# A change to a kernel

A Trainium2 kernel in raw Bass. Each change is traced through the code before it is run; then its result is given, and at the end why.

## The inputs

From the reference program:

~~~python
D_MODEL = 1024
BATCH = 1
SEQ = 256
DEPTH = 2
GRID_W = 64
CTX_LEN = 256
HEAD_DIM = 64
N_BRANCH = 4
BRANCH_W = 256
A_WIDTH = 256
NA_HEADS = 4
NA_WIN_R = 8
NA_WIN_C = 16
GQA_Q_HEADS = 4
GQA_KV_HEADS = 2
GQA_GROUP = GQA_Q_HEADS // GQA_KV_HEADS
Q_BLOCK = 128
ROPE_THETA = 10000.0
RWKV_HEADS = 4
RW = RWKV_HEADS * HEAD_DIM
LORA_W = 64
LORA_A = 64
LORA_G = 128
RW_SHIFT = 3 * RW + LORA_W + LORA_A
D_FF = 2816
NORM_EPS = 1e-6
LN_X_EPS = 64e-5
COLS_A = 3 * A_WIDTH
COLS_NA = 3 * NA_HEADS * HEAD_DIM
COLS_GQA = (GQA_Q_HEADS + 2 * GQA_KV_HEADS) * HEAD_DIM
COLS_RW = RW_SHIFT + LORA_G
D_IN = COLS_A + COLS_NA + COLS_GQA + COLS_RW
kernel_name = 'hybrid_parallel_dit_block'
_drawn_inputs = setup_inputs
def setup_inputs(seed: int = 0) -> dict:
    key = jax.random.key(seed)
    ks = iter(jax.random.split(key, 40))
    L = DEPTH
    D = D_MODEL
    def nrm(shape, scale):
        return jax.random.normal(next(ks), shape, jnp.float32) * scale
    def unif(shape, lo, hi):
        return jax.random.uniform(next(ks), shape, jnp.float32, lo, hi)
    return {
        'x': nrm((BATCH, SEQ, D), 1.0),
        'c': nrm((BATCH, D), 1.0),
        'ctx': nrm((BATCH, CTX_LEN, D), 1.0),
        'c_ctx': nrm((D,), 1.0),
        'ada_w': nrm((L, D, 6 * D), 0.5 * D ** -0.5),
        'ada_b': nrm((L, 6 * D), 0.02),
        'norm_mix_pre': 1.0 + nrm((L, D), 0.02),
        'norm_mix_post': 1.0 + nrm((L, D), 0.02),
        'norm_ffn_pre': 1.0 + nrm((L, D), 0.02),
        'norm_ffn_post': 1.0 + nrm((L, D), 0.02),
        'w_in': nrm((L, D, D_IN), D ** -0.5),
        'conv_a': nrm((L, 3, A_WIDTH), 3 ** -0.5),
        'na_bias': nrm((L, NA_HEADS, 2 * NA_WIN_R - 1, 2 * NA_WIN_C - 1), 0.1),
        'q_norm': 1.0 + nrm((L, HEAD_DIM), 0.02),
        'k_norm': 1.0 + nrm((L, HEAD_DIM), 0.02),
        'rw_mu': unif((L, 2, RW_SHIFT), 0.0, 1.0),
        'rw_w0': unif((L, 2, RW), -6.5, -1.5),
        'rw_w2': nrm((L, 2, LORA_W, RW), 0.1 * LORA_W ** -0.5),
        'rw_a0': nrm((L, 2, RW), 0.1),
        'rw_a2': nrm((L, 2, LORA_A, RW), 0.5 * LORA_A ** -0.5),
        'rw_kk': 0.85 + nrm((L, RW), 0.05),
        'rw_ka': 1.0 + nrm((L, RW), 0.05),
        'rw_rk': nrm((L, RWKV_HEADS, HEAD_DIM), 0.1),
        'rw_g2': nrm((L, LORA_G, RW), LORA_G ** -0.5),
        'rw_ln_w': 1.0 + nrm((L, RW), 0.02),
        'rw_ln_b': nrm((L, RW), 0.02),
        'w_branch': nrm((L, N_BRANCH, BRANCH_W, D), BRANCH_W ** -0.5),
        'w_gate': nrm((L, D, N_BRANCH * D), D ** -0.5),
        'b_gate': nrm((L, N_BRANCH * D), 0.02),
        'w_o': nrm((L, D, D), D ** -0.5),
        'ffn_up': nrm((L, D, 2 * D_FF), D ** -0.5),
        'ffn_conv': nrm((L, 3, 2 * D_FF), 3 ** -0.5),
        'ffn_down': nrm((L, D_FF, D), D_FF ** -0.5),
    }
def setup_inputs(seed=0):
    import zlib
    import numpy as np
    out = dict(_drawn_inputs(seed))
    spreads = {}
    factors = {'norm_mix_pre': 3.723,
     'norm_mix_post': 6.622,
     'norm_ffn_pre': 4.966,
     'norm_ffn_post': 6.781,
     'na_bias': 57.782,
     'q_norm': 33.364,
     'k_norm': 28.719,
     'rw_w2': 57.715,
     'rw_a0': 8.0,
     'rw_kk': 30.665,
     'rw_ka': 4.247,
     'rw_ln_w': 64.0,
     'rw_ln_b': 64.0,
     'b_gate': 8.0}
    for name, (base, spread) in spreads.items():
        noise = np.random.default_rng([zlib.crc32(name.encode()), seed]).standard_normal(out[name].shape)
        drawn = base * np.exp(spread * noise) if base else spread * noise
        out[name] = jnp.asarray(drawn.astype(out[name].dtype))
    for name, factor in factors.items():
        out[name] = (out[name] * factor).astype(out[name].dtype)
    return out
~~~

## The kernel

This version passes the check below. Parts that the changes do not touch are left out, as marked.

~~~python
from contextlib import ExitStack
import numpy as np
import concourse.bass as bass
from concourse import mybir
F32 = mybir.dt.float32
F32R = mybir.dt.float32r
ALU = mybir.AluOpType
ACT = mybir.ActivationFunctionType
AX = mybir.AxisListType.X
P = 128
LAYERS = 2
DM = 1024
KT = DM // P
CTX = 256
LAT = 256
T = CTX + LAT
GRID_W = 64
WIN_R, WIN_C = 8, 16
ZT = 24
DFF = 2816
FT = DFF // P
HD = 64
HEADS = 4
CH = 64
# ... lines 25 to 27 left out
EPS = 1e-6
# ... lines 29 to 37 left out
Z_R, Z_K, Z_V, Z_LORA, Z_G = 16, 18, 20, 22, 23
Z_ORDER = [12, 13, 14, 15] + list(range(12)) + list(range(16, 24))
GATE_EARLY, GATE_ORDER = (0, 1), (2, 0, 1, 3)
# ... lines 41 to 75 left out
RING = 3
SLOT_N = 256
SPLIT = 3
ABREAST = 5
FIRST = 6
FIRST_SLOTS = 4
# ... lines 82 to 87 stand in the diff
    c = np.zeros((P, NCON), np.float32)
    def put(name, a):
        c[:, CON[name]:CON[name] + a.shape[1]] = a
    put("ident", np.eye(P))
    put("ones", np.ones((P, P)))
    put("heads", (p[:, None] // HD == p[None, :] // HD).astype(np.float32))
    sw = np.zeros((P, P))
    ev = np.arange(0, P, 2)
# ... lines 96 to 108 left out
    row, col = (tok // GRID_W).astype(np.float32), (tok % GRID_W).astype(np.float32)
# ... lines 110 to 119 left out
def attention_units(l):
    tiles = range(4) if l == 0 else range(2, 4)
# ... lines 122 to 126 left out
    jobs = []
# ... lines 128 to 146 left out
    before = [("att", 0, i) for i in (4, 10, 16, 22, 28)] + chunks(0) \
        + [("gap", 0, 1)] * 2 + [("gap", 0, 2)] * 2 + [("end", 0, 0)] * 3
    after = [("gap", 1, 0), ("att", 1, 4)] + chunks(1) + [("gap", 1, 1)] * 2 + [("gap", 1, 2)] * 2
    for blocks, points in ((MOD_BEFORE, before), (MOD_AFTER, after)):
        jobs = modulation_jobs(blocks)
# ... lines 152 to 156 left out
FILL = fill_plan()
# ... lines 158 to 171 left out
def job_list():
    jobs = []
    for l in range(LAYERS):
# ... lines 175 to 220 left out
        if l in FUSED:
            jobs += [("sum", l, q) for q in (1, 2, 3, 0)] + FILL.get(("gap", l, 1), []) + FILL.get(("gap", l, 2), [])
        else:
            jobs += [("ss", l, 1)] + FILL.get(("gap", l, 1), [])
# ... lines 225 to 232 stand in the diff
PAIRED = {"LM1", "LM2", "ln", "sx", "sy", "xv", "u0", "ta", "at", "cu", "y1", "y23"}
def bank_plan():
    place, release, needs = {}, {}, {}
# ... lines 236 to 257 left out
def blocks_of(job):
    k, l = job[:2]
    if k == "mod":
        if (l, job[2]) in MOD_FIRST or job[1:] in MOD_GAP:
# ... lines 262 to 266 left out
        return [(("gate", l, job[2] // 2, job[3]), job[2] % 2)]
    if k == "wo":
        return [(("w_o", l, job[2] // 2), job[2] % 2)]
    if k == "up":
# ... lines 271 to 276 stand in the diff
    for job in JOB:
        if job == ("ss", 1, 0):
            for t in Z_ORDER[:SPLIT]:
                slots.setdefault(("w_in", 1, t // 2), len(slots))
        for raw, half in blocks_of(job):
            slots.setdefault(raw, len(slots))
            last_job[raw] = job
            if half is not None:
# ... lines 285 to 287 left out
SLOT, LAST_JOB, HALF, HALF_JOB = streams_of_weights()
HALVES = list(HALF)
def half_plan():
# ... lines 291 to 295 left out
    for m in range(len(HALVES)):
        if m < FIRST:
            k = m
        elif m in extra:
            k = extra[m]
        else:
            k, turn = turn % SPLIT, turn + 1
        slots.append(k)
        olds.append(owner.get(k))
        owner[k] = m
    return slots, olds
# ... lines 307 to 312 stand in the diff
def up_split(l, n):
    u = half_no(("up", l, 0, 0))
# ... lines 315 to 321 stand in the diff
        def sb(name, shape):
            return ctx.enter_context(nc.sbuf_tensor(name, shape, F32))
        def sem(name):
            return ctx.enter_context(nc.semaphore(name))
        con = sb("con", [P, NCON])
        vec = sb("vec", [P, LAYERS * NVEC])
        bm = sb("bm", [P, HEADS, 6, GRID_W])
        ring = sb("ring", [P, RING, KT, SLOT_N])
        cvec = sb("cvec", [P, KT, 2])
        mod = sb("mod", [P, LAYERS, 48, 2])
        amod = sb("amod", [P, 4, 8, 2])
# ... lines 333 to 340 left out
        stat = sb("stat", [P, 3, 4])
        cpad = sb("cpad", [P, KT, STRIP])
        mrow = sb("mrow", [P, 2, SLOT_N])
        ps = ctx.enter_context(nc.psum_tensor("ps", [P, NBANK, 512], F32))
# ... lines 345 to 349 left out
        def at(name, kb, shape, dtype=F32):
            return nc.alloc_sbuf_tensor_at(name, [P] + shape, dtype, offset=base + 1024 * kb)
        X = at("X", 0, [KT, T])
        YB = at("YB", 16, [KT, T])
        Z = at("Z", 32, [ZT, T])
# ... lines 355 to 370 left out
        H2 = at("H2", 100, [2, KT, T], F32R)
        UA = at("UA", 16, [2, 20, T], F32R)
        UB = at("UB", 156, [2, FT - 20, T], F32R)
        CU = at("CU", 96, [2, T])
        F = at("F", 100, [KT, T])
        SQF = at("SQF", 116, [KT, T])
        whi_at = [132, 136, 140, 112, 116, 120, 16, 20, 24]
        wlo_at = [144, 148, 152, 156, 160, 164, 156, 160, 164]
# ... lines 379 to 389 stand in the diff
            o = l * NVEC + VEC[name] + i
            return vec[:, o:o + n]
        Ef = E
        def view(f, o, *dims):
            n = int(np.prod(dims))
# ... lines 395 to 451 left out
        w_used = sem("w_used")
# ... lines 453 to 474 left out
        mm_done = sem("mm_done")
# ... lines 476 to 478 left out
        hi_done = sem("hi_done")
        lo_done = sem("lo_done")
# ... lines 481 to 498 left out
        u_lo = sem("u_lo")
# ... lines 500 to 505 left out
        h_ready = sem("h_ready")
        x_ready = sem("x_ready")
# ... lines 508 to 537 left out
        conv_half = sem("conv_half")
        silu_done = sem("silu_done")
        u_ready = sem("u_ready")
# ... lines 541 to 546 stand in the diff
            return ps[:, k:k + 2, :] if name[0] in PAIRED else ps[:, k, :]
        def even_blocks(v, z):
            if len(v.shape) == 2:
# ... lines 550 to 553 left out
        def filled(eng, name):
            eng.wait_ge(mm_done, done_at(name))
            return bank(name)
        def frees(name):
            return bank_free[RELEASE[name][0]]
        def emptied(eng, name):
            eng.wait_ge(frees(name), RELEASE[name][1])
# ... lines 561 to 584 left out
        def _(sp):
            def ada_first(n):
                o = MOD_FIRST_ORDER.index(n)
                if o >= FIRST_SLOTS:
                    sp.wait_ge(mm_done, done_at(("mod", 0, MOD_FIRST_ORDER[o - FIRST_SLOTS])))
# ... lines 590 to 593 left out
            sp.dma_start(con[:, 0:NCON_EARLY], a["const"][:, 0:NCON_EARLY]).then_inc(const_early, 16)
# ... lines 595 to 607 left out
            for n, name in enumerate(names):
                k, l = name[:2]
                if name == ("up", l, 0, 0):
                    sp.wait_ge(acc_lo, 8 * l + 8)
                    for g in range(4 * l, 4 * l + (4 if l in FUSED else 2)):
                        ada_gap(g)
                if name == ("up", l, 1, 0) and l not in FUSED:
                    for g in (4 * l + 2, 4 * l + 3):
                        sp.wait_ge(mm_done, done_at(("mod",) + MOD_GAP[g - 2]))
# ... lines 617 to 620 left out
                if n == FIRST // 2:
                    sp.dma_start(con[:, NCON_EARLY:NCON], a["const"][:, NCON_EARLY:NCON]).then_inc(const_in, 16)
                if n >= RING:
                    old = names[n - RING]
                    if (old, 0) in HALF:
                        sp.wait_ge(lo_done, max(HALF[(old, x)] for x in range(2) if (old, x) in HALF) + 1)
                    else:
                        sp.wait_ge(mm_done, done_at(LAST_JOB[old]))
                dst = ring[:, n % RING, :, :]
                if k == "ada":
                    src = a["ada_w"][l, :, name[2] * SLOT_N:(name[2] + 1) * SLOT_N]
                elif k == "w_in":
                    src = a["w_in"][l, :, name[2] * SLOT_N:(name[2] + 1) * SLOT_N]
                elif k == "gate":
                    o = name[3] * DM + name[2] * SLOT_N
                    src = a["w_gate"][l, :, o:o + SLOT_N]
                elif k == "w_o":
                    src = a["w_o"][l, :, name[2] * SLOT_N:(name[2] + 1) * SLOT_N]
# ... lines 639 to 649 stand in the diff
            def link(ins):
                links[0] += 1
                ins.then_inc(pool_chain, 1)
                pool.wait_ge(pool_chain, links[0])
            def load_small(l):
                nb = a["na_bias"]
                for h in range(HEADS):
                    for half in range(2):
                        src = bass.AP(nb.tensor,
                                      (l * HEADS + h) * BIAS_N + (5 - half) * BIAS_C + WIN_C - 1 - (GRID_W - 1),
                                      [[1, GRID_W], [BIAS_C, 6], [1, GRID_W]])
                        pool.dma_start(bm[half * HD:(half + 1) * HD, h, :, :], src).then_inc(small_in[l], 16)
            emptied(pool, ("modt", 0, 7))
            load_small(0)
            for l in range(LAYERS):
# ... lines 665 to 669 left out
                pool.wait_ge(h_ready, 16 * l + 8)
# ... lines 671 to 674 left out
                if l:
                    pool.dma_start(xsave[:, :].rearrange("(k p) t -> p k t", p=P), X[:, :, :]).then_inc(x_saved, 16)
# ... lines 677 to 756 left out
                pool.tensor_scalar(siglg[:, c0:c1], siglg[:, c0:c1], 1.0, 0.5, ALU.add, ALU.mult).then_inc(lg_done, 1)
# ... lines 758 to 766 left out
                for n, behind in enumerate(GATE_INPUT_BEHIND):
                    pool.wait_ge(mm_done, done_at((behind[0], l, 1) + behind[1:]))
                    part, k = n // 4, n % 4 * 2
# ... lines 770 to 791 left out
                if l in BRANCH_SPLIT:
                    for i in GATE_ORDER:
                        pool.wait_ge(mm_done, done_at(("br", l, KT - 1, i)))
                        pool.dma_start(X[:, 2 * i:2 * i + 2, c0:c1],
                                       a["xin"][2 * P * i:2 * P * i + 2 * P, c0:c1].rearrange("(k p) t -> p k t", p=P))\
                            .then_inc(x_back[i], 16)
                for j in range(FT):
# ... lines 799 to 808 stand in the diff
            def link(ins):
                links[0] += 1
                ins.then_inc(act_chain, 1)
                act.wait_ge(act_chain, links[0])
            def square(dst, src):
                act.activation(dst, src, ACT.Square).then_inc(sq_ready, 1)
            def norm_root(l, k):
                c0, c1 = cols(l) if k else (0, T)
                s = filled(act, ("ss", l, k))
                act.activation(rt[:, c0:c1], s[:, c0:c1], ACT.Ln, bias=eps[:, 0:1], scale=1.0 / DM)\
                   .then_inc(frees(("ss", l, k)), 1)
                emptied(act, ("ss", l, k))
                act.activation(rs[:, c0:c1], rt[:, c0:c1], ACT.Exp, scale=-0.5).then_inc(root_ready, 1)
            halves = [0]
            def split_until(n):
                while halves[0] < n:
                    m = halves[0]
                    raw, half = HALVES[m]
                    kn = FT % KT if raw[0] == "down" and raw[3] == 2 else KT
                    act.wait_ge(w_in_slot[SLOT[raw] % RING], 16 * (SLOT[raw] // RING + 1))
# ... lines 829 to 841 stand in the diff
                    if job[0] == "mod":
                        s = filled(act, job)
                        n = MOD_NO[job[1:]]
# ... lines 845 to 847 left out
                        act.activation(mrow[:, n % 2, :], s[:, 0:SLOT_N], ACT.Copy).then_inc(frees(job), 1)
            rows = [None, None]
            def norm_finish(l, k, src, dst):
# ... lines 851 to 853 left out
                ss = streams(l) if k else (0, 1)
                c0, c1 = cols(l) if k else (0, T)
                for i in range(KT + 1):
                    if i < KT:
                        act.wait_ge(h_half, 8 * no + i + 1)
                        for s in ss:
                            v = src[:, i, 256 * s:256 * s + 256]
                            ins = act.activation(v, v, ACT.Identity, bias=mod[:, l, shift + i, s:s + 1],
                                                 scale=amod[:, k, i, s:s + 1])
                        ins.then_inc(h_full, 1)
                    if i:
                        act.wait_ge(h_full, 8 * no + i)
                        act.activation(dst[:, 0, i - 1, c0:c1], src[:, i - 1, c0:c1], ACT.Copy).then_inc(h_hi, 1)
# ... lines 867 to 883 left out
            def first_high(i):
                act.wait_ge(h_full, i + 1)
                act.activation(HR[:, 0, i, :], Z[:, i, :], ACT.Copy).then_inc(h_hi, 1)
# ... lines 887 to 895 left out
            for l in range(LAYERS):
# ... lines 897 to 932 left out
                def shift_copy(d, n):
                    i, step = SHIFTS[n], 1 if d == 0 else -1
                    emptied(act, ("z", l, Z_R + i))
                    dst = [zr[d][:, 0, :], zr[d][:, 1, :], zk[d][:, 0, :], zk[d][:, 1, :],
                           vT[d][:, 0, :], vT[d][:, 1, :], lora[d]][i]
                    s0 = c0 // 256 if i < 2 else 0
                    src = Z[:, Z_R + i, :].rearrange("p (s t) -> p s t", s=2)[:, s0:, ::step]
                    act.activation(dst.rearrange("p (s t) -> p s t", s=2)[:, s0:], src, ACT.Copy,
                                   scale=omu[:, 7 * d + i:7 * d + i + 1]).then_inc(shift_half, 1)
# ... lines 942 to 953 left out
                def low_rank(d, p):
# ... lines 955 to 961 left out
                    act.activation(ksc[d][:, p, :], aa[d][:, p, :], ACT.Identity, bias=oka[:, p:p + 1],
                                   scale=hka[:, p:p + 1]).then_inc(kscale_done, 1)
# ... lines 964 to 1193 left out
                if l in FUSED:
# ... lines 1195 to 1197 left out
                    for j in range(KT):
# ... lines 1199 to 1207 left out
                        for x in streams(l):
                            ins = act.activation(OB[:, j, 256 * x:256 * x + 256], s[:, 256 * x:256 * x + 256], ACT.Copy,
                                                 scale=amod[:, 1, j, x:x + 1])
# ... lines 1211 to 1227 left out
                    for i in range(KT):
                        act.wait_ge(h_half, 8 * no + i + 1)
                        for x in streams(l):
                            v = OB[:, i, 256 * x:256 * x + 256]
                            ins = act.activation(v, v, ACT.Identity, bias=mod[:, l, 24 + i, x:x + 1],
                                                 scale=amod[:, 2, i, x:x + 1])
                        ins.then_inc(h_full, 1)
                        act.wait_ge(h_full, 8 * no + i + 1)
                        act.activation(H2[:, 0, i, c0:c1], OB[:, i, c0:c1], ACT.Copy).then_inc(h_hi, 1)
# ... lines 1237 to 1239 left out
                else:
                    act.preload_act_table_set(ROOT_TABLE)
                    for j in range(KT):
# ... lines 1243 to 1246 left out
                        act.activation(OB[:, j, c0:c1], s[:, c0:c1], ACT.Copy).then_inc(frees(("wo", l, j)), 1)
# ... lines 1248 to 1250 left out
                    for i in range(KT):
                        act.wait_ge(x_ready, 16 * l + i + 1)
# ... lines 1253 to 1256 left out
                def product_hi(j):
                    act.wait_ge(u_ready, l * FT + j + 1)
                    act.activation(hidden(0, j)[:, c0:c1], CU[:, j % 2, c0:c1], ACT.Copy).then_inc(u_hi, 1)
                for j in range(FT):
                    for g in range(2):
                        s = filled(act, ("up", l, j, g))
                        split_until(up_split(l, 2 * j + g))
                        if g == 0:
                            if j >= 2:
                                act.wait_ge(u_lo, l * FT + j - 1)
                            dst = CU[:, j % 2, c0:c1]
                        else:
                            dst = (rs, rt)[j % 2][:, c0:c1]
                        act.activation(dst, s[:, c0:c1], ACT.Copy, scale=vc(l, "ffn_conv", 44 + 22 * g + j))\
                           .then_inc(conv_half, 1)
                    if j:
# ... lines 1273 to 1280 stand in the diff
                    if j < KT - 1:
                        split_until(half_no(("down", l, j)) + 6)
                    square(SQF[:, j, c0:c1], s[:, c0:c1])
                    act.activation(F[:, j, c0:c1], s[:, c0:c1], ACT.Copy).then_inc(frees(("down", l, j)), 1)
                norm_root(l, 3)
                fill(("end", l, 0))
        @block.vector
        def _(dve):
# ... lines 1289 to 1294 left out
            def split_until(n):
                while halves[0] < n:
                    m = halves[0]
# ... lines 1298 to 1305 stand in the diff
                for job in FILL.get(point, []):
                    if job[0] == "modt":
                        _, l, n = job
                        s = filled(dve, job)
                        b = vc(l, "ada_b", 2 * n, 2).unsqueeze(2).to_broadcast([P, 2, 2])
                        dve.tensor_tensor(mod[:, l, 2 * n:2 * n + 2, :], s[:, 0:4].rearrange("p (a s) -> p a s", a=2),
                                          b, ALU.add).then_inc(frees(job), 1)
            def gains(l, ks):
# ... lines 1314 to 1316 left out
                for k in ks:
                    m, g = ((8, "mix_pre"), (16, "mix_post"), (32, "ffn_pre"), (40, "ffn_post"))[k]
                    gb = vc(l, g, 0, 8).unsqueeze(2).to_broadcast([P, 8, 2])
                    if k % 2 == 0:
                        ins = dve.scalar_tensor_tensor(amod[:, k, :, :], mod[:, l, m:m + 8, :], 1.0, gb,
                                                       ALU.add, ALU.mult)
                    else:
                        ins = dve.tensor_tensor(amod[:, k, :, :], mod[:, l, m:m + 8, :], gb, ALU.mult)
# ... lines 1325 to 1328 left out
            def norm_apply(l, k, src, tmp, dst):
                c0, c1 = cols(l) if k else (0, T)
                def low(i):
                    dve.wait_ge(h_hi, 8 * (2 * l + k // 2) + i + 1)
                    dve.tensor_tensor(dst[:, 1, i, c0:c1], tmp[:, i, c0:c1], dst[:, 0, i, c0:c1].bitcast(F32),
                                      ALU.subtract).then_inc(h_ready, 1)
# ... lines 1335 to 1340 left out
            def over_rms(l, k, src, tmp, i):
                c0, c1 = cols(l) if k else (0, T)
                dve.wait_ge(root_ready, norm_no(l, k) + 1)
                dve.tensor_tensor(tmp[:, i, c0:c1], src[:, i, c0:c1], rs[:, c0:c1], ALU.mult).then_inc(h_half, 1)
            def residual(l, k, O):
                c0, c1 = cols(l)
                dve.wait_ge(root_ready, norm_no(l, k) + 1)
                for i in range(KT + 1):
                    if i < KT:
                        dve.tensor_tensor(O[:, i, c0:c1], O[:, i, c0:c1], rs[:, c0:c1], ALU.mult).then_inc(scaled, 1)
                    if i:
                        dve.wait_ge(scaled, 8 * (2 * l + k // 2) + i)
                        for s in streams(l):
                            x = X[:, i - 1, 256 * s:256 * s + 256]
                            ins = dve.scalar_tensor_tensor(x, O[:, i - 1, 256 * s:256 * s + 256],
# ... lines 1356 to 1380 left out
            for l in range(LAYERS):
# ... lines 1382 to 1568 left out
                for d in range(2):
# ... lines 1570 to 1668 left out
                    for p in range(2):
                        if d == 1:
                            s = filled(dve, ("y1", l, d, p))
                            emptied(dve, ("y23", l, 0, p))
                            for y in range(2):
                                v = YB[side(y), 6 + p, c0:T].rearrange("p (s t) -> p s t", t=256)
                                ins = dve.tensor_tensor(v, v, out_time(s[side(y), y, c0:T]), ALU.add)
# ... lines 1676 to 1712 left out
                for J in range(4):
                    for i in GATE_ORDER:
                        if (J, i) == MEAN_AT:
                            centred()
                        for j in (2 * J, 2 * J + 1):
# ... lines 1718 to 1726 left out
                            dst = o if i == GATE_ORDER[0] else gt
# ... lines 1728 to 1753 left out
                if l in FUSED:
                    f = FUSED.index(l)
                    gains(l, (1,))
                    for j in range(KT):
# ... lines 1758 to 1769 left out
                        if j:
                            dve.wait_ge(p2_ready, 8 * f + j + 1)
                            ins = dve.tensor_tensor(SQB[:, 6, c0:c1], SQB[:, 6, c0:c1], p2, ALU.add)
# ... lines 1773 to 1781 left out
                    part = lambda q: filled(dve, ("sum", l, q))[:, c0:c1]
# ... lines 1783 to 1822 left out
                else:
# ... lines 1824 to 1833 left out
                    dve.wait_ge(x_ready, 16 * l + 8)
# ... lines 1835 to 1837 left out
                def product_lo(j):
                    dve.wait_ge(u_hi, l * FT + j + 1)
                    dve.tensor_tensor(hidden(1, j)[:, c0:c1], CU[:, j % 2, c0:c1],
                                      hidden(0, j)[:, c0:c1].bitcast(F32), ALU.subtract).then_inc(u_lo, 1)
                for j in range(FT):
                    for g in range(2):
                        split_until(up_split(l, 2 * j + g - 1))
                        dve.wait_ge(conv_half, 2 * (FT * l + j) + g + 1)
# ... lines 1846 to 1848 left out
                        link(dve.scalar_tensor_tensor(o[:, :, 1:256], s[:, :, 0:255], vc(l, "ffn_conv", 22 * g + j),
                                                      o[:, :, 1:256], ALU.mult, ALU.add))
                        dve.scalar_tensor_tensor(o[:, :, 0:255], s[:, :, 1:256], vc(l, "ffn_conv", 88 + 22 * g + j),
# ... lines 1852 to 1858 stand in the diff
                        sum_square(3, SQF, j)
                for j in range(KT):
                    emptied(dve, ("down", l, j))
                residual(l, 3, F)
                fill(("end", l, 0))
                dve.wait_ge(x_ready, 16 * l + 16)
        @block.tensor
        def _(pe):
            def job(name, ahead=0):
                g = JOB[name]
                assert g == count[0] + ahead, (name, g, count[0])
                for k, n in sorted(NEEDS[name]):
                    pe.wait_ge(bank_free[k], n)
                return bank(name)
            count = [0]
            def done(ins):
                count[0] += 1
                ins.then_inc(mm_done, 1)
            def weights(name):
                n = SLOT[name]
                pe.wait_ge(w_in_slot[n % RING], 16 * (n // RING + 1))
# ... lines 1880 to 1889 left out
            def halves(name):
                for raw in blocks_of(name):
                    m = HALF[raw]
                    pe.wait_ge(lo_done, m + 1)
                    yield whi[HALF_SLOT[m]], wlo[HALF_SLOT[m]]
            def project(name, part, c0, c1, kn=KT, made=None):
                o = job(name)
                k = 0
                for hi, lo in halves(name):
                    for i in range(min(KT, kn - k)):
                        if made:
                            pe.wait_ge(made[0], made[1] + k + 1)
                        pe.matmul(o[:, c0:c1], hi[:, i, :], part(0, k), start=(k == 0), stop=False)
                        pe.matmul(o[:, c0:c1], hi[:, i, :], part(1, k), start=False, stop=False)
                        last = pe.matmul(o[:, c0:c1], lo[:, i, :], part(0, k), start=False, stop=(k == kn - 1))
                        k += 1
                    if k < kn:
                        last.then_inc(w_used, 1)
                done(last)
            def project_first(names, part, cs, made, idle):
                outs = [job(name, n) for n, name in enumerate(names)]
                tiles = []
                for name in names:
                    tiles += halves(name)
                for _ in range(idle):
                    pe.matmul(outs[0][:, 0:256], K("ones"), con[:, 0:256], start=True, stop=True)
                order = [(k, n) for k in range(ABREAST) for n in range(len(names))]
                order += [(k, n) for n in range(len(names)) for k in range(ABREAST, KT)]
                for k, n in order:
                    c0, c1 = cs[n]
                    o, (hi, lo) = outs[n][:, c0:c1], tiles[n]
                    if n == 0:
                        pe.wait_ge(made[0], made[1] + k + 1)
                    pe.matmul(o, hi[:, k, :], part(0, k)[:, c0:c1], start=(k == 0), stop=False)
                    pe.matmul(o, hi[:, k, :], part(1, k)[:, c0:c1], start=False, stop=False)
# ... lines 1925 to 1930 stand in the diff
                        continue
                    if name[0] == "mod":
                        if name[1:] in MOD_FIRST:
                            n = MOD_FIRST_ORDER.index(name[2])
                            pe.wait_ge(ada_in[n % FIRST_SLOTS], 16 * (n // FIRST_SLOTS + 1))
                            w = ada[:, n % FIRST_SLOTS, :, :]
                        elif name[1:] in MOD_GAP:
# ... lines 1938 to 1947 left out
                    else:
# ... lines 1949 to 1951 left out
                        row = mrow[:, MOD_NO[name[1:]] % 2, :]
# ... lines 1953 to 1956 left out
            def first_products():
                names = [("z", 0, t) for t in Z_ORDER[:FIRST]]
                sum_squares(0, 0, YB)
                outs = [job(name, JOB[name] - count[0]) for name in names]
                tiles, ready = [], [0]
                def steps(ns, ks):
                    for n in ns:
                        while len(tiles) <= n:
                            tiles.append(next(halves(names[len(tiles)])))
                        hi, lo = tiles[n]
                        o = outs[n]
                        for k in ks:
                            if k >= ready[0]:
                                pe.wait_ge(h_ready, k + 1)
# ... lines 1971 to 1987 left out
            for l in range(LAYERS):
# ... lines 1989 to 2028 left out
                def low_rank(d, p):
# ... lines 2030 to 2032 left out
                    outs = [job((k, l, d, p), n) for n, k in enumerate(("wl", "al"))]
# ... lines 2034 to 2081 left out
                for d in range(2):
# ... lines 2083 to 2235 left out
                    for p in range(2):
                        o = job(("y23", l, d, p))
                        for c in range(NCH // 2 * l, NCH):
                            b, x = c // 2, c % 2
                            at_b = b if d == 0 else 2 * (b // 2) + 1 - b % 2
                            dst = slice(CH * at_b, CH * at_b + CH)
# ... lines 2242 to 2255 left out
                for J in range(4):
                    for i in GATE_ORDER:
# ... lines 2258 to 2269 left out
                        for j in (2 * J, 2 * J + 1) if l in BRANCH_SPLIT else ():
# ... lines 2271 to 2274 left out
                            half = slice(P * (j % 2), P * (j % 2) + P)
# ... lines 2276 to 2301 left out
                if l in FUSED:
# ... lines 2303 to 2315 left out
                    done(pe.matmul(o, K("ones"), XX[:, 0, c0:c1], start=True, stop=True))
                else:
                    sum_squares(l, 1, SQB)
                fill(("gap", l, 1))
                if l not in FUSED:
# ... lines 2321 to 2331 stand in the diff
                sum_squares(l, 3, SQF)
                fill(("end", l, 0))
IN_NAMES = ["const", "vecs", "cs", "xin", "w2a2", "g2", "na_bias", "ada_w", "w_in", "w_branch", "w_gate", "w_o",
            "ffn_up", "ffn_down"]
def kernel(x, c, ctx, c_ctx, ada_w, ada_b, norm_mix_pre, norm_mix_post, norm_ffn_pre, norm_ffn_post,
           w_in, conv_a, na_bias, q_norm, k_norm, rw_mu, rw_w0, rw_w2, rw_a0, rw_a2, rw_kk, rw_ka, rw_rk,
           rw_g2, rw_ln_w, rw_ln_b, w_branch, w_gate, b_gate, w_o, ffn_up, ffn_conv, ffn_down):
# ... lines 2339 to 2350 left out
    order = np.arange(ZT * P)
    q0 = Z_GQ * P
    order[q0:q0 + 256] = q0 + np.concatenate([np.arange(64) + 64 * h for h in (0, 2, 1, 3)])
    arrays = dict(
# ... lines 2355 to 2357 left out
        w2a2=np.concatenate([np.asarray(rw_w2), np.asarray(rw_a2)], axis=2).transpose(0, 2, 1, 3),
        g2=rw_g2, na_bias=na_bias, ada_w=ada_w, w_in=np.asarray(w_in)[:, :, order],
        w_branch=np.asarray(w_branch).reshape(LAYERS, DM, DM), w_gate=w_gate, w_o=w_o, ffn_up=ffn_up,
        ffn_down=ffn_down)
    nc = bacc.Bacc("TRN2", target_bir_lowering=False, num_devices=1, dynamic_dma_scratch_size=2048)
    ins, aps = {}, {}
    for n in IN_NAMES:
# ... lines 2365 to 2371 stand in the diff
~~~

## The check

Each version is built for the chip and then run in the instruction-level simulator with its race detector on. The run must end, and the outputs must be finite and agree with the reference within bounds. A version can fail by a data race, a semaphore race, a deadlock, NaN or inf, wrong values, a read of memory that it has not written, or a refusal by the build. The simulator fills memory that was never written with NaN and refuses most reads of bytes that still belong to an earlier tile.

## Change 1, to the kernel above

~~~diff
--- before.py
+++ after.py
@@ -82,6 +82,10 @@
 FUSED = (0,)
 FUSED_WIDTH = 5
 BRANCH_SPLIT = (0,)
+WIDE = 512
+K_PAIRS = FT // 2
+LAST_PAIRS = 3
+TURN_AT, ROW_AT = (3, 4, 5, 6), (8, 9)
 NBANK = 8
 def constants():
     p = np.arange(P)
@@ -225,8 +229,14 @@
             jobs += [("ss", l, 2)] + FILL.get(("gap", l, 2), [])
         for j in range(FT):
             jobs += [("up", l, j, 0), ("up", l, j, 1)]
-        jobs += [("down", l, j) for j in range(8)]
-        jobs += [("ss", l, 3)] + FILL.get(("end", l, 0), [])
+            if l == LAYERS - 1:
+                jobs += [("xt", n) for n, at in enumerate(TURN_AT) if at == j]
+                jobs += [("row", n) for n, at in enumerate(ROW_AT) if at == j]
+        if l == LAYERS - 1:
+            jobs += [("out", h, b) for h in range(2) for b in range(2)]
+        else:
+            jobs += [("down", l, j) for j in range(8)]
+            jobs += [("ss", l, 3)] + FILL.get(("end", l, 0), [])
     return {name: g for g, name in enumerate(jobs)}
 JOB = job_list()
 MOD_NO = {job[1:]: n for n, job in enumerate(j for j in JOB if j[0] == "mod")}
@@ -271,6 +281,8 @@
         return [(("up", l, job[2] // 2, job[3]), job[2] % 2)]
     if k == "down":
         return [(("down", l, job[2], q), 0) for q in range(3)]
+    if k == "out" and job[2] == 1:
+        return [(("out", job[1], n // 2), n % 2) for n in range(K_PAIRS)]
     return []
 def streams_of_weights():
     slots, last_job, halves, half_job = {}, {}, {}, []
@@ -307,6 +319,8 @@
 HALF_SLOT, HALF_OLD = half_plan()
 def half_no(job):
     return HALF[blocks_of(job)[0]]
+def first_down(l):
+    return half_no(("down", l, 0) if l < LAYERS - 1 else ("out", 0, 1))
 def fused_split(l, j):
     ahead = half_no(("wo", l, j)) + 1 + SPLIT
     return ahead if j < 4 else half_no(("up", l, 0, 0)) + 2 * (j - 4) + 1
@@ -315,7 +329,7 @@
     ahead = u + n + 1 + SPLIT
     if l in FUSED:
         ahead = max(ahead, u + FUSED_WIDTH + 1)
-    return min(ahead, half_no(("down", l, 0)) + SPLIT)
+    return min(ahead, first_down(l) + SPLIT)
 def build(nc, a, out):
     ctx = ExitStack()
     with ctx:
@@ -379,11 +393,23 @@
         whi = [at(f"whi{n}", whi_at[n], [KT, P], F32R) for n in range(FIRST + SPLIT)]
         wlo = [at(f"wlo{n}", wlo_at[n], [KT, P], F32R) for n in range(FIRST + SPLIT)]
         XX = at("XX", 168, [2, T])
+        DIAG = at("DIAG", 164, [KT, P])
+        ROW = at("ROW", 168, [2, WIDE])
+        OM = at("OM", 100, [2, 2, WIDE])
+        OSQ = at("OSQ", 116, [WIDE])
         ada = at("ada", 48, [FIRST_SLOTS, KT, SLOT_N])
         gapbuf = [at(f"gapbuf{n}", (32, 40, 112, 120)[n], [KT, SLOT_N]) for n in range(4)]
         w2a2 = at("w2a2", 126, [2, 256])
         def hidden(part, j):
             return UA[:, part, (j + 6) % 20, :] if j < 20 else UB[:, part, j - 20, :]
+        def ring_half(raw, half, kn=KT):
+            w = ring[:, SLOT[raw] % RING, :, :]
+            if raw[0] == "out":
+                flat = w.rearrange("p k n -> p (k n)")[:, KT * P * half:KT * P * half + KT * P]
+                return flat.rearrange("p (k n) -> p k n", n=P)
+            return w[:, 0:kn, P * half:P * half + P]
+        def wide(w, x):
+            return w[:, 4 * x:4 * x + 4, :].rearrange("p a n -> p (a n)")
         def K(name, n=P):
             return con[:, CON[name]:CON[name] + n]
         def vc(l, name, i=0, n=1):
@@ -541,6 +567,15 @@
         act_chain = sem("act_chain")
         dve_chain = sem("dve_chain")
         pool_chain = sem("pool_chain")
+        turned = sem("turned")
+        diag_made = sem("diag_made")
+        row_made = sem("row_made")
+        out_sq = sem("out_sq")
+        out_log = sem("out_log")
+        out_root = sem("out_root")
+        out_bias = sem("out_bias")
+        out_scaled = sem("out_scaled")
+        out_made = sem("out_made")
         stored = sem("stored")
         def bank(name):
             k = PLACE[name]
@@ -639,11 +674,20 @@
                 elif k == "up":
                     o = name[3] * DFF + name[2] * SLOT_N
                     src = a["ffn_up"][l, :, o:o + SLOT_N]
+                elif k == "out":
+                    k0, k1 = 4 * name[2], min(4 * name[2] + 4, FT)
+                    src = a["ffn_down"][LAYERS - 1, k0 * P:k1 * P, name[1] * WIDE:(name[1] + 1) * WIDE]
+                    dst = dst.rearrange("p k n -> p (k n)")[:, 0:(k1 - k0) * WIDE].rearrange("p (k n) -> p k n", n=WIDE)
                 else:
                     k0, k1 = 8 * name[3], min(8 * name[3] + 8, FT)
                     src = a["ffn_down"][l, k0 * P:k1 * P, name[2] * P:(name[2] + 1) * P]
                     dst = ring[:, n % RING, 0:k1 - k0, 0:P]
                 sp.dma_start(dst, src.rearrange("(k p) n -> p k n", p=P)).then_inc(w_in_slot[n % RING], 16)
+            for b in range(2):
+                for h in range(2):
+                    sp.wait_ge(out_made, 2 * b + h + 1)
+                    sp.dma_start(out[P * b:P * b + P, WIDE * h:WIDE * h + WIDE], OM[:, b, h, :]).then_inc(stored, 16)
+            sp.wait_ge(stored, 16 * 4)
         @block.gpsimd
         def _(pool):
             links = [0]
@@ -799,10 +843,6 @@
                     pool.wait_ge(silu_done, l * FT + j + 1)
                     u = CU[:, j % 2, c0:c1]
                     pool.tensor_tensor(u, u, (rs, rt)[j % 2][:, c0:c1], ALU.mult).then_inc(u_ready, 1)
-            for i in range(KT):
-                pool.wait_ge(x_ready, 24 + i + 1)
-                pool.dma_start(out[i * P:(i + 1) * P, :], X[:, i, CTX:T]).then_inc(stored, 16)
-            pool.wait_ge(stored, 16 * KT)
         @block.scalar
         def _(act):
             links = [0]
@@ -829,13 +869,14 @@
                     if HALF_SLOT[m] >= FIRST:
                         act.wait_ge(mm_done, done_at(("br", raw[1], KT - 1, GATE_ORDER[3])))
                     elif m >= FIRST:
-                        old = HALVES[HALF_OLD[m]][0]
+                        old, was = HALVES[HALF_OLD[m]]
                         if old[0] == "down" and old[3] < 2:
                             act.wait_ge(w_used, 2 * (KT * old[1] + old[2]) + old[3] + 1)
+                        elif old[0] == "out" and 2 * old[2] + was < K_PAIRS - 1:
+                            act.wait_ge(w_used, 2 * KT + (K_PAIRS - 1) * old[1] + 2 * old[2] + was + 1)
                         else:
                             act.wait_ge(mm_done, done_at(HALF_JOB[HALF_OLD[m]]))
-                    act.activation(whi[HALF_SLOT[m]][:, 0:kn, :],
-                                   ring[:, SLOT[raw] % RING, 0:kn, P * half:P * half + P], ACT.Copy).then_inc(hi_done, 1)
+                    act.activation(whi[HALF_SLOT[m]][:, 0:kn, :], ring_half(raw, half, kn), ACT.Copy).then_inc(hi_done, 1)
                     halves[0] += 1
             def fill(point, part=slice(None)):
                 for job in [job for job in FILL.get(point, []) if job[0] == "mod"][part]:
@@ -1273,8 +1314,37 @@
                         product_hi(j - 1)
                     emptied(act, ("up", l, j, 1))
                     act.activation(dst, dst, ACT.Silu).then_inc(silu_done, 1)
+                    if l == LAYERS - 1 and j - 1 in TURN_AT:
+                        n = TURN_AT.index(j - 1)
+                        s = filled(act, ("xt", n)).rearrange("p (i t) -> p i t", i=2)
+                        act.activation(X[:, 2 * n:2 * n + 2, 0:CTX], s, ACT.Copy).then_inc(frees(("xt", n)), 1)
+                    if l == LAYERS - 1 and j - 1 in ROW_AT:
+                        n = ROW_AT.index(j - 1)
+                        s = filled(act, ("row", n))
+                        act.activation(ROW[:, n, :], s, ACT.Copy).then_inc(frees(("row", n)), 1)
                 product_hi(FT - 1)
                 act.preload_act_table_set(ROOT_TABLE)
+                if l == LAYERS - 1:
+                    def out_square(h, b):
+                        s = filled(act, ("out", h, b))
+                        if 2 * h + b:
+                            act.wait_ge(out_sq, 2 * h + b)
+                        act.activation(OSQ[:, :], s, ACT.Square, accum_out=stat[:, 0, 2 * b + h:2 * b + h + 1]).then_inc(out_sq, 1)
+                    first = first_down(l)
+                    split_until(first + K_PAIRS + SPLIT + 1)
+                    out_square(0, 0)
+                    out_square(0, 1)
+                    split_until(first + 2 * K_PAIRS)
+                    for b in range(2):
+                        out_square(1, b)
+                        act.wait_ge(out_bias, b + 1)
+                        act.wait_ge(out_sq, 3 + b)
+                        act.activation(stat[:, 1, 2 + b:3 + b], stat[:, 0, 2 * b + 1:2 * b + 2], ACT.Ln,
+                                       bias=stat[:, 1, b:b + 1], scale=1.0 / DM).then_inc(out_log, 1)
+                        act.wait_ge(out_log, b + 1)
+                        act.activation(stat[:, 2, b:b + 1], stat[:, 1, 2 + b:3 + b], ACT.Exp, scale=-0.5)\
+                           .then_inc(out_root, 1)
+                    continue
                 for j in range(KT):
                     split_until(half_no(("down", l, j)) + (5 if j < KT - 1 else 3))
                     s = filled(act, ("down", l, j))
@@ -1298,8 +1368,7 @@
                     raw, half = HALVES[m]
                     kn = FT % KT if raw[0] == "down" and raw[3] == 2 else KT
                     dve.wait_ge(hi_done, m + 1)
-                    dve.tensor_tensor(wlo[HALF_SLOT[m]][:, 0:kn, :],
-                                      ring[:, SLOT[raw] % RING, 0:kn, P * half:P * half + P],
+                    dve.tensor_tensor(wlo[HALF_SLOT[m]][:, 0:kn, :], ring_half(raw, half, kn),
                                       whi[HALF_SLOT[m]][:, 0:kn, :].bitcast(F32), ALU.subtract).then_inc(lo_done, 1)
                     halves[0] += 1
             def fill(point):
@@ -1852,7 +1921,33 @@
                                                  o[:, :, 0:255], ALU.mult, ALU.add).then_inc(frees(("up", l, j, g)), 1)
                     if j:
                         product_lo(j - 1)
+                    if l == LAYERS - 1 and j < KT:
+                        dve.tensor_scalar(DIAG[:, j, :], K("ident"), amod[:, 3, j, 1:2], None, ALU.mult).then_inc(diag_made, 1)
                 product_lo(FT - 1)
+                if l == LAYERS - 1:
+                    def out_scale(h, b):
+                        s = filled(dve, ("out", h, b))
+                        emptied(dve, ("row", h))
+                        dve.wait_ge(out_sq, 2 * h + b + 1)
+                        dve.tensor_tensor(OM[:, b, h, :], s, ROW[:, h, :], ALU.mult).then_inc(out_scaled, 1)
+                    first = first_down(l)
+                    split_until(first + K_PAIRS + SPLIT)
+                    for b in range(2):
+                        out_scale(0, b)
+                        dve.tensor_scalar(stat[:, 1, b:b + 1], stat[:, 0, 2 * b:2 * b + 1], 1.0 / DM, EPS,
+                                          ALU.mult, ALU.add).then_inc(out_bias, 1)
+                    split_until(first + 2 * K_PAIRS)
+                    for n in range(KT // 2):
+                        emptied(dve, ("xt", n))
+                    for b in range(2):
+                        out_scale(1, b)
+                        dve.wait_ge(out_scaled, 3 + b)
+                        dve.wait_ge(out_root, b + 1)
+                        for h in range(2):
+                            o = OM[:, b, h, :].rearrange("p (i n) -> p i n", n=P)
+                            x = X[:, 4 * h:4 * h + 4, P * b:P * b + P]
+                            dve.scalar_tensor_tensor(o, o, stat[:, 2, b:b + 1], x, ALU.mult, ALU.add).then_inc(out_made, 1)
+                    continue
                 for j in range(KT):
                     split_until(half_no(("down", l, 0)) + min(3 * j + 6, 3 * KT))
                     if 0 < j < KT - 1:
@@ -1925,6 +2020,44 @@
                     last = pe.matmul(o, lo[:, k, :], part(0, k)[:, c0:c1], start=False, stop=(k == KT - 1))
                     if k == KT - 1:
                         done(last)
+            def turn_x(j):
+                for n in [n for n, at in enumerate(TURN_AT) if at == j]:
+                    o = job(("xt", n))
+                    pe.wait_ge(x_ready, 24)
+                    for i in range(2):
+                        for b in range(2):
+                            last = pe.transpose(o[:, CTX * i + P * b:CTX * i + P * b + P],
+                                                X[:, 2 * n + i, CTX + P * b:CTX + P * b + P], K("ident"))
+                    done(last)
+                for n in [n for n, at in enumerate(ROW_AT) if at == j]:
+                    o = job(("row", n))
+                    for i in range(4):
+                        pe.wait_ge(diag_made, 4 * n + i + 1)
+                        last = pe.matmul(o[:, P * i:P * i + P], K("ones"), DIAG[:, 4 * n + i, :], start=True, stop=True)
+                    done(last)
+            def project_tokens(l):
+                for h in range(2):
+                    outs = [job(("out", h, b), b) for b in range(2)]
+                    tiles = []
+                    together = K_PAIRS - LAST_PAIRS * h
+                    order = [(n, x, b) for n in range(together) for x in range(2) for b in range(2)]
+                    order += [(n, x, b) for b in range(2) for n in range(together, K_PAIRS) for x in range(2)]
+                    for n, x, b in order:
+                        if n == len(tiles):
+                            m = half_no(("out", h, 1)) + n
+                            pe.wait_ge(lo_done, m + 1)
+                            tiles.append((whi[HALF_SLOT[m]], wlo[HALF_SLOT[m]]))
+                        k, (hi, lo) = 2 * n + x, tiles[n]
+                        if h == 0 and b == 0:
+                            pe.wait_ge(u_lo, FT * l + k + 1)
+                        u = [hidden(part, k)[:, CTX + P * b:CTX + P * b + P] for part in range(2)]
+                        pe.matmul(outs[b], u[0], wide(hi, x), start=(k == 0), stop=False)
+                        pe.matmul(outs[b], u[0], wide(lo, x), start=False, stop=False)
+                        last = pe.matmul(outs[b], u[1], wide(hi, x), start=False, stop=(k == FT - 1))
+                        if k == FT - 1:
+                            done(last)
+                        elif x and b:
+                            last.then_inc(w_used, 1)
             def fill(point, kind=None):
                 for name in FILL.get(point, []):
                     if kind not in (None, name[0]):
@@ -2321,11 +2454,17 @@
                     sum_squares(l, 2, SQB)
                 fill(("gap", l, 2))
                 ups = [("up", l, j, g) for j in range(FT) for g in range(2)]
-                wide = FUSED_WIDTH if l in FUSED else SPLIT
-                project_first(ups[:wide], lambda x, k: H2[:, x, k, :], [(c0, c1)] * wide, (h_ready, 16 * l + 8),
+                wide_ups = FUSED_WIDTH if l in FUSED else SPLIT
+                project_first(ups[:wide_ups], lambda x, k: H2[:, x, k, :], [(c0, c1)] * wide_ups, (h_ready, 16 * l + 8),
                               IDLE["up"])
-                for name in ups[wide:]:
-                    project(name, lambda x, k: H2[:, x, k, c0:c1], c0, c1)
+                for n, name in enumerate(ups):
+                    if n >= wide_ups:
+                        project(name, lambda x, k: H2[:, x, k, c0:c1], c0, c1)
+                    if l == LAYERS - 1 and name[3] == 1:
+                        turn_x(name[2])
+                if l == LAYERS - 1:
+                    project_tokens(l)
+                    continue
                 for j in range(KT):
                     project(("down", l, j), lambda x, k: hidden(x, k)[:, c0:c1], c0, c1, FT,
                             made=None if j else (u_lo, FT * l))
@@ -2365,7 +2504,7 @@
         v = np.ascontiguousarray(np.asarray(arrays[n]))
         ins["in_" + n] = v
         aps[n] = nc.dram_tensor("in_" + n, v.shape, mybir.dt.from_np(v.dtype), kind="ExternalInput").ap()
-    out = nc.dram_tensor("out", (DM, LAT), F32, kind="ExternalOutput").ap()
+    out = nc.dram_tensor("out", (LAT, DM), F32, kind="ExternalOutput").ap()
     build(nc, aps, out)
     r = run_bass_kernel_spmd(nc, [ins], core_ids=[0])
-    return np.ascontiguousarray(r.results[0]["out"].T)[None]
+    return np.ascontiguousarray(r.results[0]["out"])[None]
~~~

### Trace

1. The hunks, in order.
 - Constants: WIDE 512, K_PAIRS 11, LAST_PAIRS 3, TURN_AT, ROW_AT.
 - `job_list`: adds `xt`, `row`, `out` jobs in layer 1; drops its `down` and `ss 3`.
 - `blocks_of`, `first_down`, `up_split`: 11 weight halves per `out` h.
 - Buffers DIAG (164 KB), ROW (168), OM (100), OSQ (116); helpers `ring_half`, `wide`.
 - Nine new semaphores.
 - SP: `out` weight loads and four stores. Pool: old stores removed.
 - ACT: new slot-reuse wait, X and ROW evacuation, squares, Ln, Exp.
 - DVE: DIAG, scaling, final add.
 - PE: `turn_x`, `project_tokens`, `wide` renamed to `wide_ups`.
 - DRAM output becomes (256, 1024).

2. Weight layout. A ring slot has 8*256 = 2048 words per partition. An `out` block loads four k-tiles of 512 words, exactly 2048; block 5 has k0=20, k1=22, so 1024 words. `ring_half` takes words 1024*half to +1024. For n=10 the raw block is 5, half 0, so only loaded words are read. `wide(w, x)` takes rows 4x..4x+3 of 128, one k-tile of 512 columns, and `k = 2*n + x` matches. `raw[3]` is tested only after `raw[0] == "down"`, so the three-entry names do not index out of range.

3. Ring reuse. SP waits for `lo_done` of the larger half present of name n-3; for a single-half block the `if (old, x) in HALF` filter serves. `lo_done` follows `hi_done`, so both readers are finished.

4. Is the `w_used` count right? Layer 0 `down`: `project` increments after two of three halves, 8 times, giving 16 = `2 * KT`. Each `out` h increments on `x and b` except where k=21: n=0..9, ten, equal to `K_PAIRS - 1`. For old (h, n) ACT waits 16+10h+n+1. First: n=0, h=0 gives 17. Last used: half first+21 (h=1, n=10) replaces n=7, value 34. For n=10 of h=0 the wait is `mm_done` of the half's job. The count closes.

5. Does the split form a cycle? ACT runs to first+14 before `out_square(0, 0)`. Half first+14 replaces h=1 n=0 and waits for `w_used` 27. PE reaches that with `lo_done` for first+11, and DVE has split through first+13 before its first `out_scale`. So PE can advance, ACT finishes, and both squares run. ACT then goes to first+21; first+17 needs PE to use n=3, whose low half first+14 DVE makes after `out_scale(0, 1)`. That needs only squares already issued. In h=1, pairs 8, 9, 10 remain together for both b, three pairs in three slots, and no later half replaces them. No cycle.

6. Job order and banks. PE issues `up(j,1)`, then `turn_x(j)`, as the job list does; TURN_AT starts at 3, beyond the three jobs of `project_first`. ACT evacuates xt n at j = TURN_AT[n]+1, after the next pair of up jobs, so the bank is held over two more jobs. `job(("out", h, b), b)` has ahead 0 and 1, and b=0 completes first for both h.
 The four out banks are never released. If (1,0) were placed on (0,0)'s bank PE would stop. The placing lines are left out; there are eight banks and these are the final four jobs, so nothing printed forces sharing.

7. Transposes. `pe.wait_ge(x_ready, 24)` equals 16*1+8, all layer 1 mixing residuals. Each transpose writes columns 256i+128b. ACT copies 512 words to `X[:, 2n:2n+2, 0:CTX]`, so X[token, k, 128b+channel] results; DVE later reads `X[:, 4*h:4*h+4, P*b:P*b+P]`, the matching tiles. Sources are columns 256..511, destinations 0..255, disjoint. Layer 1 works on the latent stream from there on. The PSUM page of the Trainium skill says `first_mm` clears bits, not data, so four starts in one bank preserve earlier columns.

8. DIAG and ROW. DVE multiplies the identity by `amod[:, 3, j, 1:2]`, stream 1, for j=0..7. PE waits `4*n + i + 1`: 1..4 after up 8, 5..8 after up 9. Ones times a diagonal gives that diagonal on every row. When is gain 3 written? The call is in left-out lines; no gains call follows the up loop before `residual(l, 3, F)` in the printed part, so it sits earlier. DVE is strict FIFO, and `link` waits stand between it and the reads.

9. Overlaps, in KB: UB needs 2*2*2 = 8, ending at 164; DIAG is 164..168; ROW 168..172, the extent of XX. Slots 5 and 8 of `wlo` share 164, but the printed turn uses slots 0..2 apart from the starting halves and the hidden extras. Extras wait on `br` jobs, and the printed wide-up path belongs to layer 0. XX's printed use is under FUSED.
 OM is 100..108 and OSQ 116..118, both inside H2. H2's last readers are the ups; ACT and DVE write only after `filled` of an out job, which is later in `mm_done` order. TensorE matmuls complete in program order, as the tensor page of the Trainium skill states. CU (96..100) and UA (16..96) are clear.

10. Operand legality. The out matmul takes 128 stationary columns and 512 moving F32R columns into one fp32 bank. `out_scale` has one PSUM input and one SBUF input. The final `scalar_tensor_tensor` has two SBUF inputs and a pointer scalar all at partition 0. The new copies into `X` and `ROW` are fp32.

11. Statistics. Squares write `stat[:, 0, 2b+h]`, and `out_sq` reaches 1, 2, 3, 4 in order (0,0), (0,1), (1,0), (1,1). DVE waits for the exact value before reading the same bank, so ACT and DVE do not collide there. DVE writes `stat[:, 1, b]` = sum/1024 + EPS; ACT waits `out_bias` b+1 and `out_sq` 3+b, takes Ln with that bias, waits `out_log`, then Exp with -0.5. That is the inverse root over all 1024 channels. OSQ rewrites wait for the previous `out_sq`. The 3x4 stat fits this use.

12. Final add and stores. DVE waits `out_scaled` 3+b, covering OM[b,0] and OM[b,1], and `out_root` b+1, then increments `out_made` in b, h order; SP waits 2b+h+1 in that order. Each store sends [128, 512] to rows 128b, columns 512h. The final 64 on `stored` covers four DMAs. Returning without the transpose matches the new shape. The waits removed with Pool's stores have no remaining partner.

13. Names. Would `wide` be shadowed in the PE function? The printed assignment was renamed. `at` inside the list comprehensions is local to them and does not replace the allocator.

14. Weighing: no certain fault was found. The riskiest access is ACT overwriting `whi` while PE still holds a pair for both token blocks; `elif x and b: last.then_inc(w_used, 1)` closes it. What remains is unseen bank placement and the hidden gains call. The forecast is a pass.

Verdict before the run: it passes the check (chance of passing: 82 in 100).

### Result

The version passed the check. It also gave the right result on a Trainium2 chip.

## Why change 1 passed

A near version failed with a data race:

~~~text
PsumBankConflict: PSUM bank conflict (core 0): Activation READ(ps) and the earlier DVE READ(ps) both use PSUM bank 5, partitions 0-31, and nothing orders them: the earlier instruction is DVE instruction #1450 and engine Activation is only synchronized with DVE instructions through #1447.
Prior Instruction I-7209 : DVE TensorTensor wait:S[bank_free1]>=79 out=[dt.float32@OM_95_set:[[2048, 128], [1, 512]]] in=[dt.float32@ps_set+2560:[[4096, 128], [1, 512]], dt.float32@ROW_94_set:[[1024, 128], [1, 512]]] op=AluOpType.mult  update:S[out_scaled]++1
[cut]
~~~

From that version to this one:

~~~diff
--- before.py
+++ after.py
@@ -1929,4 +1929,5 @@
                         s = filled(dve, ("out", h, b))
                         emptied(dve, ("row", h))
+                        dve.wait_ge(out_sq, 2 * h + b + 1)
                         dve.tensor_tensor(OM[:, b, h, :], s, ROW[:, h, :], ALU.mult).then_inc(out_scaled, 1)
                     first = first_down(l)
@@ -1934,5 +1935,4 @@
                     for b in range(2):
                         out_scale(0, b)
-                        dve.wait_ge(out_sq, b + 1)
                         dve.tensor_scalar(stat[:, 1, b:b + 1], stat[:, 0, 2 * b:2 * b + 1], 1.0 / DM, EPS,
                                           ALU.mult, ALU.add).then_inc(out_bias, 1)
~~~

The easiest place to break was the pair of reads of each `out` bank. ACT squares the bank in `out_square`, and DVE multiplies the same bank in `out_scale`. Both start once `filled` sees `mm_done`, which orders each after PE but not against the other. The line that keeps it right is `dve.wait_ge(out_sq, 2 * h + b + 1)`, placed before the multiply; the square itself increments `out_sq`, so DVE reads only after ACT has finished.

The near version waited on `out_sq` only after `out_scale(0, b)`, which protected the statistic but not the bank, and its `out_scale(1, b)` had no such wait before the multiply. Its message names two reads of bank 5, ACT's and DVE's I-7209. That TensorTensor reads `ps_set+2560`, which is 5 * 512, and writes the start of OM, so it is `out_scale(0, 0)`. The printed part of the message does not show the ACT instruction, but `out_square(0, 0)` is the only ACT read of that result in the printed code, and the added wait orders exactly that square before the multiply.

The rule is in the message and in the Trainium skill's PSUM page: two engines on one bank and quadrant at once collide, reads against reads included. In one PSUM bank and quadrant, bytes that both only read still need an order.

The trace in hindsight. The forecast was right. Step 11 decided it: "DVE waits for the exact value before reading the same bank" is the order that the near version lacked. Step 14 ranked the `whi` reuse as riskiest, while the printed failure concerned the PSUM reads that step 11 had closed.

Step 6 left the placing of the four `out` banks to unseen lines; the completed run settles that PE did not stop on them. Step 8 guessed where gain 3 is computed; the correct values settle that DIAG had it. Step 9 leaned on left-out lines for the extra slots and XX; the clean race check settles those overlaps for this run.

To carry over. When a change lets ScalarE and VectorE both read a matmul result from one PSUM bank, check that a completion wait stands before the second engine's PSUM read itself, not merely before its use of the first engine's statistic.
